# Two-layer network: attention, state-space and gated branches with Strassen matrix products

A Trainium2 kernel in Tile, and a series of changes to it. Each change is traced through the code, then its result is given.

The kernel keeps nearly all working data in one 152 KB-per-partition `arena` tile, and `A32`, `A16`, `HL` and `COMB` name byte ranges of it that are reused as buffers die. The large matrix products run on the tensor engine with fp16 hi/lo splits, either as seven Strassen products per column pair (`pair_products`) or directly (`first_pair`, `linear2`, `mm_tok`). `do` only collects closures in `units`; the closing loop runs them in order and, before each run that has a `prep`, also prepares the weights of the next unit that has one. Work tiles come from slot pools (`q2` 12, `whi` and `wlo` 9, `raw` 3, `bank` and `aux` 4 each), and DRAM tiles such as `xdr` and `xdr2` hold the residual stream. Semaphores are generated from the recorded accesses, so each read follows the latest earlier write of the same bytes in code order.

## The inputs

The reference program's inputs, by name, type and shape:

~~~text
x: float32 [1, 1024, 1024]
norm_mix_pre: float32 [1, 1024]
norm_mix_post: float32 [1, 1024]
norm_mlp_pre: float32 [1, 1024]
norm_mlp_post: float32 [1, 1024]
w_in: float32 [1, 1024, 3328]
rel_bias: float32 [32, 8]
sinks: float32 [1, 8]
lam_re: float32 [1, 32, 64]
lam_im: float32 [1, 32, 64]
log_dt: float32 [1, 32]
b_re: float32 [1, 32, 64, 16]
b_im: float32 [1, 32, 64, 16]
c_re: float32 [1, 32, 16, 64]
c_im: float32 [1, 32, 16, 64]
d_skip: float32 [1, 512]
w_glu: float32 [1, 512, 512]
w_attn_branch: float32 [1, 512, 1024]
w_ssm_branch: float32 [1, 512, 1024]
w_out: float32 [1, 1024, 1024]
w_ff_in: float32 [1, 1024, 4096]
w_ff_out: float32 [1, 4096, 1024]
norm_g_2: float32 [1, 1024]
w_in_2: float32 [1, 1024, 7680]
ln_g_2: float32 [1, 512]
ln_b_2: float32 [1, 512]
w_s_2: float32 [1, 8, 128, 128]
b_s_2: float32 [1, 8, 128]
conv_w_2: float32 [1, 3, 512]
conv_b_2: float32 [1, 512]
w_pool_2: float32 [1, 4, 128, 128]
pool_scale_2: float32 [1, 512]
w_pa_2: float32 [1, 512, 1024]
w_pb_2: float32 [1, 512, 1024]
w_pc_2: float32 [1, 512, 1024]
w_o_2: float32 [1, 1024, 1024]
final_g_2: float32 [1024]
~~~

## The kernel

This version passes the check below. Parts that the changes do not touch are left out, as marked.

~~~python
from contextlib import ExitStack
import numpy as np
import concourse.bass as bass
import concourse.tile as tile
from concourse import mybir
from concourse._compat import with_exitstack
from concourse.masks import make_identity
F32 = mybir.dt.float32
F16 = mybir.dt.float16
I32 = mybir.dt.int32
AF = mybir.ActivationFunctionType
ALU = mybir.AluOpType
P = 128
T = 1024
D = 1024
H = 512
NT = T // P
KB = 1024
NEG = -1e30
SW = 256.0
SH = 8.0
SA = 16.0
SR = 4.0
SB = 0.125
UNH = 1.0 / (SW * SH)
MAGIC = 12582912.0
LOG2E = 1.4426950408889634
LN2_HI = 0.693145751953125
LN2_LO = 1.42860682030941723e-6
PIO2_1 = 1.5703125
PIO2_2 = float(np.floor((np.pi / 2 - 1.5703125) * 2.0**22) / 2.0**22)
PIO2_3 = float(np.pi / 2 - 1.5703125 - PIO2_2)
POOLW = (2, 4, 8, 16)
TOK = (0, 4, 1, 5, 2, 6, 3, 7)
P1, P6, P5, P7, P2, P4, P3 = range(7)
@with_exitstack
def kernel_body(ctx: ExitStack, tc: tile.TileContext, I: dict, out: bass.AP, dbg=None):
    nc = tc.nc
    dbg = dbg or {}
    pa = ctx.enter_context(tc.tile_pool(name="arena", bufs=1))
    pw = ctx.enter_context(tc.tile_pool(name="work", bufs=1))
    psm = ctx.enter_context(tc.tile_pool(name="small", bufs=1))
    pps = ctx.enter_context(tc.tile_pool(name="ps", bufs=8, space=bass.MemoryType.PSUM))
    pdr = ctx.enter_context(tc.tile_pool(name="dram", bufs=1, space=bass.MemoryType.DRAM))
    R = 152
    NW, NQ = 9, 12
    arena = pa.tile([P, R * KB // 4], F32, tag="arena", name="arena")
    arena16 = arena.bitcast(F16)
    def A32(kb, n):
        o = int(kb * KB) // 4
        return arena[:, o:o + n]
    def A16(kb, n):
        o = int(kb * KB) // 2
        return arena16[:, o:o + n]
    def HL(kb, nch):
        n = nch * T
        hi = A16(kb, n).rearrange("p (k t) -> p k t", k=nch)
        lo = A16(kb + 2 * nch, n).rearrange("p (k t) -> p k t", k=nch)
        return hi, lo
    def COMB(kb):
        n = 7 * 4 * H
        hi = A16(kb, n).rearrange("p (i k t) -> p i k t", i=7, k=4)
        lo = A16(kb + 28, n).rearrange("p (i k t) -> p i k t", i=7, k=4)
        return hi, lo
    uid = [0]
    def nm(s):
        uid[0] += 1
        return f"{s}_{uid[0]}"
    def q2(name, n=H):
        t = pw.tile([P, H], F32, tag="q2", name=nm(name), bufs=NQ)
        return t if n == H else t[:, 0:n]
    def bank(name):
        return pps.tile([P, H], F32, tag="bank", name=nm(name), bufs=4)
    def aux(name):
        return pps.tile([P, H], F32, tag="aux", name=nm(name), bufs=4)
    units = []
    def do(run, prep=None):
        units.append([prep, run])
        return run
    ready = [0]
    def prepare(n):
        for pre in [u[0] for u in units if u[0]][ready[0]:n]:
            pre()
        ready[0] = max(ready[0], n)
    def small(shape, tag, bufs=1, dt=F32):
        return psm.tile(list(shape), dt, tag=tag, name=nm(tag), bufs=bufs)
    TS, STT, TT = nc.vector.tensor_scalar, nc.vector.scalar_tensor_tensor, nc.vector.tensor_tensor
    ACT = nc.scalar.activation
    MM = nc.tensor.matmul
    ident = small([P, P], "ident")
    make_identity(nc, ident)
    mhalf = small([P, 1], "mhalf")
    nc.vector.memset(mhalf, -0.5)
    def dump(name, ap):
        if name in dbg:
            nc.sync.dma_start(out=dbg[name], in_=ap)
    def split(hi, lo, src, scale):
        ACT(hi, src, AF.Copy, scale=scale)
        STT(lo, src, scale, hi, ALU.mult, ALU.subtract)
    def bcast_row(dst, src):
        nc.sync.dma_start(out=dst, in_=src.partition_broadcast(P))
    def load_k(W, rows, c0):
        raw = pw.tile([P, 4, 256], F32, tag="raw", name=nm("raw"), bufs=3)
        nc.sync.dma_start(out=raw, in_=rows(W)[:, :, c0:c0 + 256])
        return raw
    def hl_tile():
        return tuple(pw.tile([P, 4, P], F16, tag=n, name=nm(n), bufs=NW) for n in ("whi", "wlo"))
    def prep(W, c0, rows):
        r0, r1 = load_k(W, rows[0], c0), load_k(W, rows[1], c0)
        b11, b12 = r0[:, :, 0:P], r0[:, :, P:2 * P]
        b21, b22 = r1[:, :, 0:P], r1[:, :, P:2 * P]
        ws = [None] * 7
        def put(i, src):
            ws[i] = hl_tile()
            split(*ws[i], src, SW)
        def diff(a, b):
            t = q2("tw").rearrange("p (k n) -> p k n", k=4)
            TT(t, a, b, ALU.subtract)
            return t
        put(P1, b11)
        t1 = diff(b12, b11)
        t2 = diff(b22, t1)
        put(P6, t2)
        put(P5, t1)
        put(P7, diff(b22, b12))
        put(P2, b21)
        put(P4, diff(b21, t2))
        put(P3, b22)
        return ws
    def rows_of(h):
        return lambda W: W.rearrange("(h k p) n -> h p k n", h=2, p=P)[h]
    HALVES = (rows_of(0), rows_of(1))
    def pair_products(ws, act, cb, scale, dest=None, cols=(0, H), view=None):
        n = cols[1] - cols[0]
        sl = slice(*cols)
        vw = view or (lambda a: a)
        b1, b2, b3 = bank("b1"), bank("b2"), bank("b3")
        def prod(i, b, first):
            whi, wlo = ws[i]
            for k in range(4):
                MM(b[:, 0:n], whi[:, k], act[0][:, i, k, sl], start=(first and k == 0), stop=False, skip_group_check=not first)
                MM(b[:, 0:n], whi[:, k], act[1][:, i, k, sl], start=False, stop=False, skip_group_check=not first)
                MM(b[:, 0:n], wlo[:, k], act[0][:, i, k, sl], start=False, stop=(k == 3), skip_group_check=not first)
        o1, o2, o3 = b1[:, 0:n], b2[:, 0:n], b3[:, 0:n]
        def place(c, s):
            if dest is None:
                t = q2("c", n)
                return t, t
            d = dest(c, s, sl)
            return d, d
        prod(P1, b1, True)
        p1s = q2("p1", n)
        ACT(p1s, o1, AF.Copy, scale=scale)
        prod(P6, b2, True)
        u2 = q2("u2", n)
        STT(u2, o2, scale, p1s, ALU.mult, ALU.add)
        prod(P5, b3, True)
        prod(P7, b2, False)
        u3 = q2("u3", n)
        STT(u3, o2, scale, p1s, ALU.mult, ALU.add)
        d, r = place(1, 1)
        STT(d, vw(o3), scale, vw(u3), ALU.mult, ALU.add)
        cb(1, 1, r, 1.0)
        prod(P2, b1, False)
        if dest is None:
            cb(0, 0, o1, scale)
        else:
            d, r = place(0, 0)
            ACT(d, vw(o1), AF.Copy, scale=scale)
            cb(0, 0, r, 1.0)
        prod(P4, b2, False)
        d, r = place(0, 1)
        STT(d, vw(o2), scale, vw(p1s), ALU.mult, ALU.add)
        cb(0, 1, r, 1.0)
        prod(P3, b3, False)
        d, r = place(1, 0)
        STT(d, vw(o3), scale, vw(u2), ALU.mult, ALU.add)
        cb(1, 0, r, 1.0)
    def nothing(c, s, ap, scale):
        pass
    def strassen(W, c0, act, cb, scale, **kw):
        st = {}
        do(lambda: pair_products(st["ws"], act, cb, scale, **kw), lambda: st.update(ws=prep(W, c0, HALVES)))
    def linear2(W, c0, act, cb, scale):
        ws = []
        def prepare():
            raw = load_k(W, lambda w: w.rearrange("(k p) n -> p k n", p=P), c0)
            for c in range(2):
                ws.append(hl_tile())
                split(*ws[c], raw[:, :, c * P:(c + 1) * P], SW)
        def run():
            for c in range(2):
                hi, lo = ws[c]
                bs = [bank("pl") for _ in range(2)]
                for k in range(4):
                    for w, a in ((hi, act[0]), (hi, act[1]), (lo, act[0])):
                        for s in range(2):
                            MM(bs[s], w[:, k], a[:, k, s * H:(s + 1) * H], start=(k == 0 and w is hi and a is act[0]),
                               stop=(k == 3 and w is lo))
                for s in range(2):
                    cb(c, s, bs[s], scale)
        do(run, prepare)
    def first_pair(W, c0, C, a21, cb, scale):
        ws = []
        def prepare():
            for h in range(2):
                raw = load_k(W, HALVES[h], c0)
                for c in range(2):
                    w = hl_tile()
                    split(*w, raw[:, :, c * P:(c + 1) * P], SW)
                    ws.append(w)
        def run():
            for s in range(2):
                for c in range(2):
                    b = bank("pq")
                    for k in range(8):
                        hi, lo = ws[2 * (k // 4) + c]
                        if s == 1 and k < 4:
                            ahi, alo = (a21.mov(i, k) for i in range(2))
                        else:
                            i = (P1, P2)[k // 4] if s == 0 else P4
                            ahi, alo = C[0][:, i, k % 4, :], C[1][:, i, k % 4, :]
                        for w, a in ((hi, ahi), (hi, alo), (lo, ahi)):
                            o = b if len(a.shape) == 2 else b.rearrange("p (a b) -> p a b", a=a.shape[1])
                            MM(o, w[:, k % 4], a, start=(k == 0 and w is hi and a is ahi), stop=(k == 7 and w is lo))
                    cb(c, s, b, scale)
        do(run, prepare)
    def load_w_row(W, row, hi, lo):
        raw = pw.tile([P, D], F32, tag="raw", name=nm("raw"), bufs=3)
        nc.sync.dma_start(out=raw, in_=W[row:row + P, :])
        split(hi, lo, raw, SW)
    def mm_tok(bs, acts, ws, t):
        tk = slice(t * P, (t + 1) * P)
        nk = len(ws)
        for k in range(nk):
            (ahi, alo), (whi, wlo) = acts[k], ws[k]
            for a, w in ((ahi, whi), (ahi, wlo), (alo, whi)):
                for s in range(2):
                    MM(bs[s], a[:, tk], w[:, s * H:(s + 1) * H], start=(k == 0 and a is ahi and w is whi),
                       stop=(k == nk - 1 and a is alo))
    def rstd(ss, n, eps):
        v = small([P, 1], "rs_v", 3)
        if ss.shape[1] == 2:
            TT(v, ss[:, 0:1], ss[:, 1:2], ALU.add)
            TS(v, v, 1.0 / n, eps, ALU.mult, ALU.add)
        else:
            TS(v, ss, 1.0 / n, eps, ALU.mult, ALU.add)
        r = small([P, 1], "rs_r", 3)
        nc.gpsimd.tensor_tensor(r, v, mhalf, ALU.pow)
        return r
    def sumsq(srcs, junks):
        ss = small([P, 2], "ss", 3)
        for i in range(2):
            ACT(junks[i], srcs[i], AF.Square, accum_out=ss[:, i:i + 1])
        return ss
    def norm_halves(xs, gs):
        hs = [q2("hn") for _ in range(2)]
        rs = rstd(sumsq(xs, hs), D, 1e-6)
        for i in range(2):
            STT(hs[i], xs[i], rs, gs[i], ALU.mult, ALU.mult)
        return hs
    def tr4(src):
        b = aux("tr")
        for k in range(4):
            nc.tensor.transpose(b[:, k * P:(k + 1) * P], src[:, k * P:(k + 1) * P], ident)
        return b
    v4 = lambda a: a.rearrange("p (k q) -> p k q", k=4)
    class Flat:
        def __init__(self, kb):
            self.a = [A16(kb + 4 * i, 4 * H).rearrange("p (k t) -> p k t", k=4) for i in range(2)]
        def put(self, t):
            return [a[:, :, (t - 4) * P:(t - 3) * P] for a in self.a]
        def mov(self, i, k):
            return self.a[i][:, k, :]
    def put_T(hs, t, C, a21, keep, later=False):
        sl = slice((t % 4) * P, (t % 4 + 1) * P)
        def put(i, src):
            split(C[0][:, i, :, sl], C[1][:, i, :, sl], v4(src), SH)
        x1, x2 = tr4(hs[0]), tr4(hs[1])
        if t < 4:
            put(P1, x1)
            ACT(keep(0, t), v4(x1), AF.Copy)
            put(P2, x2)
            ACT(keep(1, t), v4(x2), AF.Copy)
            return
        split(*a21.put(t), v4(x1), SH)
        if later:
            ACT(keep(2, t), v4(x1), AF.Copy)
            put(P4, x2)
            ACT(keep(3, t), v4(x2), AF.Copy)
            return
        c21 = q2("a21")
        ACT(c21, x1, AF.Copy)
        put(P4, x2)
        s1, s2 = q2("s1"), q2("s2")
        TT(s1, x2, c21, ALU.add)
        TT(v4(s2), v4(s1), keep(0, t - 4), ALU.subtract)
        TT(v4(c21), keep(0, t - 4), v4(c21), ALU.subtract)
        put(P6, s2)
        put(P5, s1)
        put(P7, c21)
        TT(v4(s2), keep(1, t - 4), v4(s2), ALU.subtract)
        put(P3, s2)
    def sums_later(C, K):
        def put(i, src):
            split(C[0][:, i], C[1][:, i], src, SH)
        a11, a12, a21, a22 = K
        TT(a22, a21, a22, ALU.add)
        TT(a21, a11, a21, ALU.subtract)
        TT(a11, a22, a11, ALU.subtract)
        put(P6, a11)
        put(P5, a22)
        put(P7, a21)
        TT(a12, a12, a11, ALU.subtract)
        put(P3, a12)
    def halves(a):
        return [a[:, 0:H], a[:, H:2 * H]]
    x = I["x"].rearrange("b s d -> (b s) d")
    w_in = I["w_in"][0]
    hC = COMB(0)
    a21_1 = Flat(144)
    g_pre = A32(140, D)
    K32 = [A32(92 + 8 * q, 4 * H).rearrange("p (k t) -> p k t", k=4) for q in range(4)]
    @do
    def _():
        for t in range(NT):
            xs = [q2("x") for _ in range(2)]
            for i in range(2):
                nc.sync.dma_start(out=xs[i], in_=x[t * P:(t + 1) * P, i * H:(i + 1) * H])
            if t == 0:
                nc.gpsimd.dma_start(out=g_pre, in_=I["norm_mix_pre"][0].partition_broadcast(P))
            if t == 1:
                prepare(1)
            put_T(norm_halves(xs, halves(g_pre)), t, hC, a21_1,
                  lambda q, t: K32[q][:, :, (t % 4) * P:(t % 4 + 1) * P], later=True)
    q_t = A32(56, 4 * T).rearrange("p (c t) -> p c t", c=4)
    kk = A32(72, 2 * T).rearrange("p (a t) -> p a t", a=2)
    vtok = A32(80, NT * P).rearrange("p (n f) -> p n f", n=NT)
    vT = A32(136, T)
    def cb_kv(c, s, ap, scale):
        ACT((kk[:, 0], vT)[c][:, s * H:(s + 1) * H], ap, AF.Copy, scale=scale)
    def cb_q0(c, s, ap, scale):
        ACT(q_t[:, c, s * H:(s + 1) * H], ap, AF.Copy, scale=scale)
    first_pair(w_in, 512, hC, a21_1, cb_kv, UNH)
    first_pair(w_in, 0, hC, a21_1, cb_q0, UNH * 0.125)
    bias_t = A32(84, 8 * 256).rearrange("p (h s) -> p h s", h=8)
    sink = small([P, 8], "sink")
    @do
    def _():
        nc.vector.tensor_copy(kk[0:64, 1, :], kk[64:128, 0, :])
        nc.vector.tensor_copy(kk[64:128, 1, :], kk[0:64, 0, :])
        for i in range(2):
            pt = tr4(vT[:, i * H:(i + 1) * H])
            nc.vector.tensor_copy(vtok[:, 4 * i:4 * i + 4, :], pt.rearrange("p (n f) -> p n f", n=4))
        sums_later(hC, K32)
    strassen(w_in, 256, hC, nothing, UNH * 0.125, dest=lambda c, s, sl: q_t[:, 2 + c, s * H:(s + 1) * H])
    @do
    def _():
        relb = small([33, 8], "relb")
        nc.vector.memset(relb, 1.0)
        nc.gpsimd.dma_start(out=relb[0:32, :], in_=I["rel_bias"])
        hot = A32(92, 384)[0:33, :]
        nc.gpsimd.dma_start(out=hot, in_=I["onehot"])
        relrep = A32(94, 8 * P)[0:33, :].rearrange("p (h m) -> p h m", h=8)
        nc.vector.tensor_copy(relrep, relb.unsqueeze(2).to_broadcast([33, 8, P]))
        vrow = A32(108, 8 * 384).rearrange("p (h i) -> p h i", h=8)
        for h in range(8):
            pb = aux("pbias")
            MM(pb[:, 0:384], relrep[:, h, :], hot, start=True, stop=True)
            nc.scalar.copy(vrow[:, h, :], pb[:, 0:384])
        bdr = pdr.tile([P, 8 * 384], F32, tag="bdr", name="bdr")
        nc.gpsimd.dma_start(out=bdr, in_=vrow.rearrange("p h i -> p (h i)"))
        skew = bass.AP(bdr.tensor, bdr.offset + 127, [[8 * 384 - 1, P], [384, 8], [1, 256]])
        nc.gpsimd.dma_start(out=bias_t, in_=skew)
        nc.gpsimd.dma_start(out=sink, in_=I["sinks"][0].partition_broadcast(P))
    G, PS_, C = 32, 64, 16
    NP = G // 2
    Bf = A32(124, 512).rearrange("p (i r c) -> p i r c", i=2, r=NP)
    CT = A32(126, 512).rearrange("p (i r c) -> p i r c", i=2, r=NP)
# ... lines 380 to 386 left out
    def tmp(n):
        a = A32(toff[0], n)
        toff[0] += n * 4 / KB
        assert toff[0] <= 108
        return a
    def cmul(outr, outi, ar, ai, br, bi, t1, t2, neg_i=False):
        TT(t1, ar, br, ALU.mult)
        TT(t2, ai, bi, ALU.mult)
        TT(outr, t1, t2, ALU.subtract)
        TT(t1, ar, bi, ALU.mult)
        TT(t2, ai, br, ALU.mult)
        if neg_i:
            STT(outi, t1, -1.0, t2, ALU.mult, ALU.subtract)
        else:
            TT(outi, t1, t2, ALU.add)
    @do
    def _():
        L16 = tmp(3 * P)[0:16, :].rearrange("p (i m) -> p i m", i=3)
        nc.gpsimd.dma_start(out=L16[:, 0, :], in_=I["lam_re"][0].rearrange("(r a) p -> r (a p)", a=2))
        nc.gpsimd.dma_start(out=L16[:, 1, :], in_=I["lam_im"][0].rearrange("(r a) p -> r (a p)", a=2))
        ldt = small([16, 2], "ldt")
        nc.gpsimd.dma_start(out=ldt, in_=I["log_dt"][0].rearrange("(r a) -> r a", a=2))
        nc.vector.tensor_copy(L16[:, 2, :].rearrange("p (a q) -> p a q", a=2), ldt.unsqueeze(2).to_broadcast([16, 2, 64]))
        plp = aux("plp")
        for i in range(3):
            nc.tensor.transpose(plp[:, i * 16:(i + 1) * 16], L16[:, i, :], ident[0:16, 0:16])
# ... lines 413 to 415 left out
        def EXP(dst, src, n):
# ... lines 417 to 420 left out
            TS(t, xc, LOG2E, MAGIC, ALU.mult, ALU.add)
            TS(k, t, -MAGIC, None, ALU.add)
            STT(r, k, -LN2_HI, xc, ALU.mult, ALU.add)
            STT(r, k, -LN2_LO, r, ALU.mult, ALU.add)
            TS(p, r, 1.0 / 5040, None, ALU.mult)
            for c in (1.0 / 720, 1.0 / 120, 1.0 / 24, 1.0 / 6, 0.5, 1.0):
                STT(p, p, c, r, ALU.add, ALU.mult)
# ... lines 428 to 571 left out
    def _():
        for n in range(NT + 1):
            if n < NT:
                attend(n)
            if n:
                values(n - 1)
    udr = pdr.tile([512, T], F32, tag="udr", name="udr")
    zdr = pdr.tile([512, T], F32, tag="zdr", name="zdr")
# ... lines 580 to 585 left out
        def _(u0=u0):
            for c in range(2):
                nc.sync.dma_start(out=udr[(u0 + c) * P:(u0 + c + 1) * P, :], in_=us[c])
    xo = [56.0]
    def xa(n):
        a = A32(xo[0], n)
        xo[0] += n * 4 / KB
        assert xo[0] <= 108, xo[0]
        return a
# ... lines 595 to 597 left out
    CA = xa(2 * 4 * 9 * 16).rearrange("p (i r d c) -> p i r d c", i=2, r=4, d=9)
    Gt = xa(1024).rearrange("p (i r d c) -> p i r d c", i=2, r=4, d=8)
    Vt = Gt.rearrange("p i r d c -> p i r (d c)")
    GT = xa(1024).rearrange("p (i r m) -> p i r m", i=2, r=4)
# ... lines 602 to 621 left out
        def abc(a, d):
            return a[:, 0:d, p0:p0 + 4].rearrange("p d r -> p r d").unsqueeze(3).to_broadcast([P, 4, d, C])
        def cbc(a, d):
            return a[:, p0:p0 + 4, :].unsqueeze(2).to_broadcast([P, 4, d, C])
# ... lines 626 to 648 left out
    def ssm_scan(uc):
        U = Ut[:, 8 * uc:8 * uc + 8, :]
        S = [aux("S") for _ in range(2)]
# ... lines 652 to 690 left out
    def _():
        nc.vector.memset(Kt, 0.0)
        uv = udr.rearrange("(g c) (j n) -> j c g n", c=C, j=8)
        for j in range(8):
            nc.sync.dma_start(out=Ut[(7 - j) * C:(8 - j) * C], in_=uv[j])
        for uc in range(4):
            ssm_tables(uc)
            ssm_scan(uc)
    mdr = pdr.tile([D, T], F32, tag="mdr", name="mdr")
    gate = {}
    def cb_gate(c, s, ap, scale):
        th = ap if scale == 1.0 else q2("th")
        ACT(th, ap, AF.Tanh, scale=0.5 if scale == 1.0 else 0.5 * scale)
        gate[c, s] = th
    for c0 in range(0, 8, 2):
        strassen(w_in, 1280 + c0 * P, hC, cb_gate, UNH)
        def cb_attn(c, s, ap, scale, c0=c0):
            th = gate[c, s]
            STT(th, th, 1.0, ap, ALU.add, ALU.mult)
            nc.sync.dma_start(out=mdr[(c0 + c) * P:(c0 + c + 1) * P, s * H:(s + 1) * H], in_=th)
# ... lines 711 to 716 left out
    def _():
        for c in range(4):
            nc.sync.dma_start(out=zf[:, c].rearrange("p j n -> p (j n)"), in_=zdr[c * P:(c + 1) * P, :])
            split(jn(z_hl[0][:, c]), jn(z_hl[1][:, c]), zf[:, c].rearrange("p j n -> p n j"), SA)
    for c0 in range(0, 4, 2):
        def cb_glu(c, s, ap, scale, c0=c0):
            sl = slice(s * H, (s + 1) * H)
            th = q2("thz")
            ACT(th, ap, AF.Tanh, scale=scale)
            v = zf[:, c0 + c, :, s * 64:(s + 1) * 64].rearrange("p j n -> p n j")
            STT(jn(th), jn(th), 1.0, v, ALU.add, ALU.mult)
            split(z2_hl[0][:, c0 + c, sl], z2_hl[1][:, c0 + c, sl], th, 0.5 * SA)
        linear2(I["w_glu"][0], c0 * P, z_hl, cb_glu, 0.5 / (SW * SA))
    m_hl = HL(56, 8)
    def wtile(hi_kb, lo_kb):
        return A16(hi_kb, D), A16(lo_kb, D)
    wo = [wtile(88 + 2 * k, (104 + 2 * k) if k < 2 else (124 + 2 * (k - 2))) for k in range(8)]
    for c0 in range(0, 8, 2):
        strassen(w_in, 2304 + c0 * P, hC, cb_gate, UNH)
        def cb_ssm(c, s, ap, scale, c0=c0):
            sl = slice(s * H, (s + 1) * H)
            ma = q2("ma")
            nc.sync.dma_start(out=ma, in_=mdr[(c0 + c) * P:(c0 + c + 1) * P, sl])
            th = gate[c, s]
            STT(th, th, 1.0, ap, ALU.add, ALU.mult)
            TT(th, th, ma, ALU.add)
            split(m_hl[0][:, c0 + c, sl], m_hl[1][:, c0 + c, sl], th, 0.5 / SW)
        linear2(I["w_ssm_branch"][0], c0 * P, z2_hl, cb_ssm, 1.0)
        @do
        def _(c0=c0):
            for k in (c0, c0 + 1):
                load_w_row(I["w_out"][0], k * P, *wo[k])
    g_post, g_mlp = A32(136, D), A32(140, D)
    xdr = pdr.tile([T, D], F32, tag="xdr", name="xdr")
    xdr2 = pdr.tile([T, D], F32, tag="xdr2", name="xdr2")
# ... lines 752 to 756 left out
    def _():
        bcast_row(g_post, I["norm_mix_post"][0])
        bcast_row(g_mlp, I["norm_mlp_pre"][0])
        hs = {}
        for t in range(NT + 1):
            if t < NT:
                rows = slice(t * P, (t + 1) * P)
                ps = [bank("po") for _ in range(2)]
                mm_tok(ps, m_k, wo, t)
                xs = [q2("xr") for _ in range(2)]
                for i in range(2):
                    nc.sync.dma_start(out=xs[i], in_=x[rows, i * H:(i + 1) * H])
                ys = [q2("y") for _ in range(2)]
                rs = rstd(sumsq(ps, ys), D, 1e-6 * (SW * SA) ** 2)
                for i in range(2):
                    STT(ys[i], ps[i], rs, halves(g_post)[i], ALU.mult, ALU.mult)
                    TT(ys[i], ys[i], xs[i], ALU.add)
                    nc.sync.dma_start(out=xdr[rows, i * H:(i + 1) * H], in_=ys[i])
                    if "x1" in dbg:
                        nc.sync.dma_start(out=dbg["x1"][rows, i * H:(i + 1) * H], in_=ys[i])
                hs[t] = norm_halves(ys, halves(g_mlp))
            if t:
                put_T(hs.pop(t - 1), t - 1, h2C, a21_2, lambda q, t: keep2[q][:, :, t * P:(t + 1) * P])
    facc = A32(112, NT * D).rearrange("p (t n) -> p t n", t=NT)
    r2 = [HL(56 + 8 * (j % 3 if j < 15 else 3), 2) for j in range(16)]
    FFU = 1.0 / (SW * SR)
    def cb_ff(j):
        def cb(c, s, ap, scale):
            r = ap
            if scale != 1.0:
                r = q2("r")
                ACT(r, ap, AF.Relu, scale=scale)
            STT(r, r, 0.0, r, ALU.max, ALU.mult)
            hi, lo = (a[:, c, s * H:(s + 1) * H] for a in r2[j])
            ACT(hi, r, AF.Copy)
            TT(lo, r, hi, ALU.subtract)
        return cb
    def ff_in(j):
        strassen(I["w_ff_in"][0], j * 256, h2C, cb_ff(j), UNH * 2.0)
    def acts_of(pairs):
        return [(r2[j][0][:, c], r2[j][1][:, c]) for j in pairs for c in range(2)]
    def w_rows(ws, row, ks):
        @do
        def _():
            for k in ks:
                load_w_row(I["w_ff_out"][0], row + k * P, *ws[k])
    def ff_out(g, ws):
        @do
        def _():
            acts = acts_of((2 * g, 2 * g + 1))
            for t in range(NT):
                ps = [bank("pf") for _ in range(2)]
                mm_tok(ps, acts, ws, t)
                for s in range(2):
                    fs = facc[:, t, s * H:(s + 1) * H]
                    if g == 0:
                        nc.scalar.copy(fs, ps[s])
                    else:
                        TT(fs, fs, ps[s], ALU.add)
    first_pair(I["w_ff_in"][0], 0, h2C, a21_2, cb_ff(0), UNH * 2.0)
    wg = [[wtile((80, 96)[g % 2] + 2 * k, (88, 104)[g % 2] + 2 * k) for k in range(4)] for g in range(6)]
    wl = [wtile(88 + 2 * k, 100 + 2 * k) for k in range(6)] + [wtile(144, 146), wtile(148, 150)]
    ff_in(1)
    for g in range(6):
        w_rows(wg[g], g * 512, range(2))
        if g < 5:
# ... lines 823 to 825 left out
            ff_in(2 * g + 3)
        else:
            w_rows(wg[g], g * 512, range(2, 4))
            ff_in(12)
# ... lines 830 to 835 left out
            w_rows(wl, 3072, range(6, 8))
    h3C = COMB(0)
    cut = lambda kb: A32(kb, 8 * 256).rearrange("p (s e) -> p s e", e=256)[:, :, 192:256]
    v2 = lambda a: a.rearrange("p (s e) -> p s e", e=64)
    g_fpost = [cut(4), cut(32)]
    g_n2 = [cut(20), cut(48)]
    keep3 = lambda q, t: facc[:, t, q * H:(q + 1) * H].rearrange("p (k c) -> p k c", k=4)
    class InFacc:
        a = [A16(128, 4 * 4 * H).rearrange("p (t h k c) -> p h t k c", t=4, h=4, k=4)[:, i] for i in range(2)]
        def put(self, t):
            return [a[:, t - 4] for a in self.a]
        def mov(self, i, k):
            return self.a[i][:, :, k, :]
    a21_3 = InFacc()
    @do
    def _():
        for gs, n_ in ((g_fpost, "norm_mlp_post"), (g_n2, "norm_g_2")):
            for h in range(2):
                src = I[n_][0, h * H:(h + 1) * H]
                nc.sync.dma_start(out=gs[h], in_=src.rearrange("(s e) -> s e", e=64).partition_broadcast(P))
        acts = acts_of(range(12, 16))
        hs = {}
        for t in range(NT + 1):
            if t < NT:
                rows = slice(t * P, (t + 1) * P)
                ps = [bank("pf") for _ in range(2)]
                mm_tok(ps, acts, wl, t)
                xs = [q2("xr") for _ in range(2)]
                fs = [facc[:, t, s * H:(s + 1) * H] for s in range(2)]
                for s in range(2):
                    nc.sync.dma_start(out=xs[s], in_=xdr[rows, s * H:(s + 1) * H])
                    TT(fs[s], fs[s], ps[s], ALU.add)
                hn = [q2("hn") for _ in range(2)]
                rs = rstd(sumsq(fs, hn), D, 1e-6 * (SW * SR) ** 2)
                for s in range(2):
                    STT(v2(fs[s]), v2(fs[s]), rs, g_fpost[s], ALU.mult, ALU.mult)
                    TT(xs[s], fs[s], xs[s], ALU.add)
                    nc.sync.dma_start(out=xdr2[rows, s * H:(s + 1) * H], in_=xs[s])
                    if "x2" in dbg:
                        nc.sync.dma_start(out=dbg["x2"][rows, s * H:(s + 1) * H], in_=xs[s])
                rs = rstd(sumsq(xs, hn), D, 1e-6)
                for s in range(2):
                    STT(v2(hn[s]), v2(xs[s]), rs, g_n2[s], ALU.mult, ALU.mult)
                hs[t] = hn
            if t:
                put_T(hs.pop(t - 1), t - 1, h3C, a21_3, keep3)
    w2 = I["w_in_2"][0]
    br_a, br_b, br_c = HL(56, 4), HL(72, 4), HL(88, 4)
    vg = A32(104, 4 * T).rearrange("p (c t) -> p c t", c=4)
    vln = A32(120, 8 * 512).rearrange("p (n f) -> p n f", n=8)
    ua = A32(88, 4 * T).rearrange("p (c t) -> p c t", c=4)
    xb = vg
    yc = A32(120, 4 * T).rearrange("p (c t) -> p c t", c=4)
    wmT = A32(136, 8 * P).rearrange("p (g t) -> p g t", g=8)
    bsb = A32(140, 512).rearrange("p (c t) -> p c t", c=4)
    lng, lnb = A32(142, 512), A32(144, 512)
    wpool = A32(146, 512).rearrange("p (g d) -> p g d", g=4)
    cols = small([P, 20], "cols")
    inv = small([P, 16], "inv")
    def into(buf, c0):
        return lambda c, s, sl: buf[:, c0 + c, s * H + sl.start:s * H + sl.stop]
    def cb_act(buf, c0, func):
        def cb(c, s, ap, scale):
            ACT(buf[:, c0 + c, s * H:(s + 1) * H], ap, func, scale=scale)
        return cb
    first_pair(w2, 512, h3C, a21_3, cb_act(vg, 0, AF.Gelu_apprx_tanh), UNH)
    @do
    def _():
        for c in range(4):
            for a in range(2):
                nc.gpsimd.dma_start(out=bsb[a * 64:(a + 1) * 64, c, :], in_=I["b_s_2"][0, 2 * c + a].partition_broadcast(64))
        nc.gpsimd.dma_start(out=lng, in_=I["ln_g_2"][0].partition_broadcast(P))
        nc.gpsimd.dma_start(out=lnb, in_=I["ln_b_2"][0].partition_broadcast(P))
        nc.gpsimd.dma_start(out=wpool, in_=I["w_pool_2"][0].rearrange("g c d -> c g d"))
        for i in range(2):
            wsr = q2("wsr").rearrange("p (g s) -> p g s", g=4)
            nc.gpsimd.dma_start(out=wsr, in_=I["w_s_2"][0, 4 * i:4 * i + 4].rearrange("g t s -> t g s"))
            nc.gpsimd.affine_select(out=wsr, in_=wsr, pattern=[[0, 4], [-1, P]], compare_op=ALU.is_ge, fill=0.0, base=0,
                                    channel_multiplier=1)
            pt = tr4(wsr.rearrange("p g s -> p (g s)"))
            nc.vector.tensor_copy(wmT[:, 4 * i:4 * i + 4, :], pt.rearrange("p (g t) -> p g t", g=4))
        cols_r = q2("cols_r")[0:20, 0:P]
        nc.gpsimd.dma_start(out=cols_r[0:12, :], in_=I["conv_w_2"][0].rearrange("k (c p) -> (k c) p", p=P))
        nc.gpsimd.dma_start(out=cols_r[12:16, :], in_=I["conv_b_2"][0].rearrange("(c p) -> c p", p=P))
        nc.gpsimd.dma_start(out=cols_r[16:20, :], in_=I["pool_scale_2"][0].rearrange("(c p) -> c p", p=P))
        pcl = aux("pcl")
        nc.tensor.transpose(pcl[:, 0:20], cols_r, ident[0:20, 0:20])
        nc.vector.tensor_copy(cols, pcl[:, 0:20])
        for i in range(16):
            nc.vector.memset(inv[:, i:i + 1], 1.0 / (i + 1))
    strassen(w2, 768, h3C, cb_act(vg, 2, AF.Gelu_apprx_tanh), UNH)
    @do
    def _():
        for n in range(NT):
            pt = aux("pvl")
            for c in range(4):
                nc.tensor.transpose(pt[:, c * P:(c + 1) * P], vg[:, c, n * P:(n + 1) * P], ident)
            st = small([P, 6], "bnst", 2)
            nc.vector.bn_stats(st, pt)
            mv = small([P, 2], "bnmv", 2)
            nc.vector.bn_aggr(mv, st)
            rs = rstd(mv[:, 1:2], 1.0, 1e-5)
            y = vln[:, n, :]
            TS(y, pt, mv[:, 0:1], rs, ALU.subtract, ALU.mult)
            TT(y, y, lng, ALU.mult)
            TT(y, y, lnb, ALU.add)
    for c0 in (0, 2):
        strassen(w2, c0 * P, h3C, cb_act(ua, c0, AF.Gelu_apprx_tanh), UNH)
    @do
    def _():
        for c in range(4):
            for hf in range(2):
                pt = aux("psg")
                for k in range(4):
                    n = 4 * hf + k
                    for a in range(2):
                        g = 2 * c + a
                        MM(pt[a * 64:(a + 1) * 64, k * P:(k + 1) * P], vln[:, n, g * 64:(g + 1) * 64], wmT[:, g, :],
                           start=True, stop=True)
                sg = q2("sg")
                sv = sg.rearrange("p (n t) -> p n t", n=4)
                TT(sv, pt.rearrange("p (n t) -> p n t", n=4), bsb[:, c, :].unsqueeze(1).to_broadcast([P, 4, P]), ALU.add)
                dst = ua[:, c, hf * H:(hf + 1) * H]
                TT(dst, dst, sg, ALU.mult)
    def cb_silu(buf, br, c0):
        def cb(c, s, ap, scale):
            sl = slice(s * H, (s + 1) * H)
            b = buf[:, c0 + c, sl]
            th = q2("ths")
            ACT(th, ap, AF.Tanh, scale=0.5 * scale)
            STT(th, th, 1.0, ap, ALU.add, ALU.mult)
            TT(th, th, b, ALU.mult)
            split(br[0][:, c0 + c, sl], br[1][:, c0 + c, sl], th, 0.5 * scale * SB)
        return cb
    for c0 in (0, 2):
        strassen(w2, 1024 + c0 * P, h3C, cb_silu(ua, br_a, c0), UNH)
    for c0 in (0, 2):
        strassen(w2, 1536 + c0 * P, h3C, nothing, UNH, dest=into(xb, c0))
    def cb_mul(buf, c0):
        def cb(c, s, ap, scale):
            b = buf[:, c0 + c, s * H:(s + 1) * H]
            STT(b, ap, scale, b, ALU.mult, ALU.mult)
        return cb
    yb = A32(88, 4 * T).rearrange("p (c t) -> p c t", c=4)
    for c0 in (0, 2):
        strassen(w2, 2560 + c0 * P, h3C, cb_mul(xb, c0), UNH)
        @do
        def _(c0=c0):
            for c in (c0, c0 + 1):
                y, o = xb[:, c, :], yb[:, c, :]
                TS(o, y, cols[:, 8 + c:9 + c], cols[:, 12 + c:13 + c], ALU.mult, ALU.add)
                STT(o[:, 1:], y[:, :T - 1], cols[:, 4 + c:5 + c], o[:, 1:], ALU.mult, ALU.add)
                STT(o[:, 2:], y[:, :T - 2], cols[:, c:c + 1], o[:, 2:], ALU.mult, ALU.add)
    for c0 in (0, 2):
        strassen(w2, 2048 + c0 * P, h3C, cb_mul(yb, c0), UNH)
    for c0 in (0, 2):
        strassen(w2, 3072 + c0 * P, h3C, cb_silu(yb, br_b, c0), UNH)
    wsum = [A32(104 + 4 * i, T) for i in range(4)]
    for c0 in (0, 2):
        strassen(w2, 3584 + c0 * P, h3C, nothing, UNH, dest=lambda c, s, sl: wsum[c][:, s * H:(s + 1) * H])
        @do
        def _(c0=c0):
            for c in (c0, c0 + 1):
                w = POOLW[c]
                xc = wsum[c - c0]
                cur, m = xc, 1
                while m < w:
                    nx = wsum[3] if cur is wsum[2] else wsum[2]
                    TT(nx[:, m:], cur[:, m:], cur[:, :T - m], ALU.add)
                    nc.vector.tensor_copy(nx[:, 0:m], cur[:, 0:m])
                    cur, m = nx, 2 * m
                pl = yc[:, c, :]
                STT(pl[:, w:], cur[:, w:], 1.0 / w, xc[:, w:], ALU.mult, ALU.subtract)
                TT(cur[:, 0:w], cur[:, 0:w], inv[:, 0:w], ALU.mult)
                TT(pl[:, 0:w], cur[:, 0:w], xc[:, 0:w], ALU.subtract)
                for s in range(2):
                    pp = aux("pp")
                    sl = slice(H * s, H * s + H)
                    MM(pp, wpool[:, c, :], pl[:, sl], start=True, stop=True)
                    ACT(pl[:, sl], pp, AF.Copy, scale=cols[:, 16 + c:17 + c])
    for c0 in (0, 2):
        strassen(w2, 4096 + c0 * P, h3C, cb_silu(yc, br_c, c0), UNH)
    m2 = HL(104, 8)
    mac = [[A32(136 + 4 * c + 2 * s, H) for s in range(2)] for c in range(2)]
    br = (br_a, br_b, br_c)
    wb = (I["w_pa_2"][0], I["w_pb_2"][0], I["w_pc_2"][0])
    for c0 in range(0, 8, 2):
        for i in range(3):
            strassen(w2, 4608 + i * D + c0 * P, h3C, cb_gate, UNH)
            def cb_p(c, s, ap, scale, i=i, c0=c0):
                th, m = gate[c, s], mac[c][s]
                if i == 0:
                    STT(m, th, 1.0, ap, ALU.add, ALU.mult)
                else:
                    STT(th, th, 1.0, ap, ALU.add, ALU.mult)
                    TT(m, th, m, ALU.add)
                if i == 2:
                    sl = slice(s * H, (s + 1) * H)
                    split(m2[0][:, c0 + c, sl], m2[1][:, c0 + c, sl], m, 0.5 / SW)
            linear2(wb[i], c0 * P, br[i], cb_p, 1.0)
    wo2 = [wtile(144 + 4 * k, 146 + 4 * k) for k in range(2)] + [wtile(4 * k, 4 * k + 2) for k in range(6)]
    g_fin = A32(56, D)
    m2_k = [(m2[0][:, k], m2[1][:, k]) for k in range(8)]
    @do
    def _():
        for k in range(8):
            load_w_row(I["w_o_2"][0], k * P, *wo2[k])
        bcast_row(g_fin, I["final_g_2"])
        for t in range(NT):
            rows = slice(t * P, (t + 1) * P)
            ps = [bank("pw") for _ in range(2)]
            mm_tok(ps, m2_k, wo2, t)
            xs = [q2("xr") for _ in range(2)]
            for s in range(2):
                nc.sync.dma_start(out=xs[s], in_=xdr2[rows, s * H:(s + 1) * H])
                STT(xs[s], ps[s], 1.0 / (SW * SB), xs[s], ALU.mult, ALU.add)
            hs = norm_halves(xs, halves(g_fin))
            for s in range(2):
                nc.sync.dma_start(out=out[rows, s * H:(s + 1) * H], in_=hs[s])
    for pre, run in units:
        if pre is not None:
            prepare(2 + [u[1] for u in units if u[0]].index(run))
        run()
def _onehot():
    i = np.arange(384)
    dist = 255 - i
    ok = (dist >= 0) & (dist < 128)
    d = np.maximum(dist, 0)
    df = np.maximum(d, 1).astype(np.float32)
    large = 16 + (np.log(df / np.float32(16)) / np.float32(np.log(128 / 16)) * np.float32(16)).astype(np.int32)
    b = np.where(d < 16, d, np.minimum(large, 31))
    m = np.zeros((33, 384), np.float32)
    m[b[ok], i[ok]] = 1.0
    m[32, ~ok] = NEG
    return m
_INS = [
    "x", "norm_mix_pre", "norm_mix_post", "norm_mlp_pre", "norm_mlp_post", "w_in", "rel_bias", "sinks", "lam_re",
    "lam_im", "log_dt", "b_re", "b_im", "c_re", "c_im", "d_skip", "w_glu", "w_attn_branch", "w_ssm_branch", "w_out",
    "w_ff_in", "w_ff_out", "norm_g_2", "w_in_2", "ln_g_2", "ln_b_2", "w_s_2", "b_s_2", "conv_w_2", "conv_b_2",
    "w_pool_2", "pool_scale_2", "w_pa_2", "w_pb_2", "w_pc_2", "w_o_2", "final_g_2",
]
_OUTS = [((1, T, D), "float32")]
def kernel(**inputs):
    import concourse.bacc as _bacc
    from concourse.bass_utils import run_bass_kernel_spmd as _run
    nc = _bacc.Bacc("TRN2", target_bir_lowering=False, num_devices=1)
    arrays, args = {}, {}
    host = {name: inputs[name] for name in _INS}
    host["onehot"] = _onehot()
    for name, a in host.items():
        a = np.ascontiguousarray(a)
        arrays[f"in_{name}_dram"] = a
        args[name] = nc.dram_tensor(f"in_{name}_dram", a.shape, mybir.dt.from_np(a.dtype), kind="ExternalInput").ap()
    shape, dtype = _OUTS[0]
    o = nc.dram_tensor("out_0_dram", shape, mybir.dt.from_np(np.dtype(dtype)), kind="ExternalOutput").ap()
# ... lines 1091 to 1095 left out
~~~

## The check

Each version is built for the chip and then run in the instruction-level simulator with its race detector on. The run must end, and the outputs must be finite and agree with the reference within bounds. A version can fail by a data race (a PSUM bank conflict among them), a semaphore race, a deadlock, NaN or inf, wrong values, a read of memory that it has not written, or a refusal by the build. The simulator fills memory that was never written with NaN and refuses most reads of bytes that still belong to an earlier tile. Tile gives a tile its slot at its first write; tiles of one tag take their slots in the order in which the code first writes them, while other ready work may be reordered; a deadlock over slots is found when the kernel is built.

## Change 1, to the kernel above

~~~diff
--- before.py
+++ after.py
@@ -892,13 +892,6 @@
     wpool = A32(146, 512).rearrange("p (g d) -> p g d", g=4)
     cols = small([P, 20], "cols")
     inv = small([P, 16], "inv")
-    def into(buf, c0):
-        return lambda c, s, sl: buf[:, c0 + c, s * H + sl.start:s * H + sl.stop]
-    def cb_act(buf, c0, func):
-        def cb(c, s, ap, scale):
-            ACT(buf[:, c0 + c, s * H:(s + 1) * H], ap, func, scale=scale)
-        return cb
-    first_pair(w2, 512, h3C, a21_3, cb_act(vg, 0, AF.Gelu_apprx_tanh), UNH)
     @do
     def _():
         for c in range(4):
@@ -923,6 +916,13 @@
         nc.vector.tensor_copy(cols, pcl[:, 0:20])
         for i in range(16):
             nc.vector.memset(inv[:, i:i + 1], 1.0 / (i + 1))
+    def into(buf, c0):
+        return lambda c, s, sl: buf[:, c0 + c, s * H + sl.start:s * H + sl.stop]
+    def cb_act(buf, c0, func):
+        def cb(c, s, ap, scale):
+            ACT(buf[:, c0 + c, s * H:(s + 1) * H], ap, func, scale=scale)
+        return cb
+    first_pair(w2, 512, h3C, a21_3, cb_act(vg, 0, AF.Gelu_apprx_tanh), UNH)
     strassen(w2, 768, h3C, cb_act(vg, 2, AF.Gelu_apprx_tanh), UNH)
     @do
     def _():
@@ -1033,18 +1033,18 @@
                     sl = slice(s * H, (s + 1) * H)
                     split(m2[0][:, c0 + c, sl], m2[1][:, c0 + c, sl], m, 0.5 / SW)
             linear2(wb[i], c0 * P, br[i], cb_p, 1.0)
-    wo2 = [wtile(144 + 4 * k, 146 + 4 * k) for k in range(2)] + [wtile(4 * k, 4 * k + 2) for k in range(6)]
+    wo = [wtile(144 + 4 * k, 146 + 4 * k) for k in range(2)] + [wtile(4 * k, 4 * k + 2) for k in range(6)]
     g_fin = A32(56, D)
-    m2_k = [(m2[0][:, k], m2[1][:, k]) for k in range(8)]
+    m_k = [(m2[0][:, k], m2[1][:, k]) for k in range(8)]
     @do
     def _():
         for k in range(8):
-            load_w_row(I["w_o_2"][0], k * P, *wo2[k])
+            load_w_row(I["w_o_2"][0], k * P, *wo[k])
         bcast_row(g_fin, I["final_g_2"])
         for t in range(NT):
             rows = slice(t * P, (t + 1) * P)
             ps = [bank("pw") for _ in range(2)]
-            mm_tok(ps, m2_k, wo2, t)
+            mm_tok(ps, m_k, wo, t)
             xs = [q2("xr") for _ in range(2)]
             for s in range(2):
                 nc.sync.dma_start(out=xs[s], in_=xdr2[rows, s * H:(s + 1) * H])
~~~

The change places the second layer's setup unit ahead of its `first_pair` and renames the final unit's `wo2` and `m2_k` to `wo` and `m_k`. Two things are to be checked: whether earlier units deferred by `do` still see their own `wo` and `m_k` when they run, and whether `a21_3` keeps what `put_T` wrote, despite `wmT` and `bsb`, until `first_pair` has read it.

`do` only appends to `units`; every `run` executes in the closing loop `for pre, run in units:`, after the last assignment in `kernel_body`. `def _(c0=c0):` binds `c0` but not `wo`, so the first layer's units read the final `wo` and `m_k`. `cb_ssm` splits its result into `m_hl = HL(56, 8)`, 56-88 KB, while `m_k` now names `m2 = HL(104, 8)`, 104-136 KB.

The first layer's `mm_tok` loads its first stationary block from 104 KB, which this layer uses as fp32 storage: `K32[1]` spans 100-108 KB and `xa` hands out `A32` views up to 108. Read as fp16, low halves of fp32 words are arbitrary bits, and about one pattern in 32 is NaN. NaN enters the PE array as weights. The rebound `wo` also puts `w_out` rows over `hC`, but those are finite.

`a21_3` covers 128-144 KB. The setup unit writes `wmT` (136-140 KB) and `bsb` (140-142 KB) before `first_pair` reads there. This second fault lies in the second layer, so the first layer's `mm_tok` breaks first.

Verdict: it produces NaN or inf.

Result: the version produced NaN or inf.

~~~text
NonfiniteError: the PE array's copy of I-4536's weights has 235 nan elements, 1.434326171875%
~~~

## Change 2, to the kernel above

~~~diff
--- before.py
+++ after.py
@@ -181,7 +181,7 @@
     def strassen(W, c0, act, cb, scale, **kw):
         st = {}
         do(lambda: pair_products(st["ws"], act, cb, scale, **kw), lambda: st.update(ws=prep(W, c0, HALVES)))
-    def linear2(W, c0, act, cb, scale):
+    def linear2(W, c0, act, cb, scale, early=None):
         ws = []
         def prepare():
             raw = load_k(W, lambda w: w.rearrange("(k p) n -> p k n", p=P), c0)
@@ -189,6 +189,8 @@
                 ws.append(hl_tile())
                 split(*ws[c], raw[:, :, c * P:(c + 1) * P], SW)
         def run():
+            if early:
+                early()
             for c in range(2):
                 hi, lo = ws[c]
                 bs = [bank("pl") for _ in range(2)]
@@ -325,10 +327,11 @@
     def _():
         for t in range(NT):
             xs = [q2("x") for _ in range(2)]
-            for i in range(2):
-                nc.sync.dma_start(out=xs[i], in_=x[t * P:(t + 1) * P, i * H:(i + 1) * H])
+            with tc.high_priority():
+                for i in range(2):
+                    nc.sync.dma_start(out=xs[i], in_=x[t * P:(t + 1) * P, i * H:(i + 1) * H])
             if t == 0:
-                nc.gpsimd.dma_start(out=g_pre, in_=I["norm_mix_pre"][0].partition_broadcast(P))
+                nc.sync.dma_start(out=g_pre, in_=I["norm_mix_pre"][0].partition_broadcast(P))
             if t == 1:
                 prepare(1)
             put_T(norm_halves(xs, halves(g_pre)), t, hC, a21_1,
~~~

The change adds an `early` hook to `linear2`, puts the first unit's `x` loads under `tc.high_priority()`, and issues the `g_pre` load from `nc.sync`. Two things are to be checked: whether the prioritised `xs` loads still take `q2` slots in an order that leaves every `hn` tile a slot, and whether the `g_pre` load is complete before `norm_halves` reads it.

Each trip makes four `q2` tiles: two `xs`, then the two `hn` of `norm_halves`. With `later=True`, `put_T` never reaches `c21`, and `prepare(1)` fills only `raw`, `whi` and `wlo`. So 32 tiles pass through `NQ` = 12 slots, three trips deep. First writes within a tag keep code order, so priority cannot move a later trip's `xs` ahead of an earlier trip's `hn`. The thirteenth tile, an `xs` of trip 3, waits for readers in trip 0 (`sumsq`, `STT`, transposes), which need no later tile. No circle forms.

The `g_pre` load is traced before trip 0's `norm_halves`, so the `STT` reading `gs[i]` depends on that write and waits for its semaphore. The Trainium skill's DMA page states that the full 16 means all data landed, for SP as for GpSimd, so queue order carries no weight for the data. The `xs` load of trip 3 needs a slot whose release depends, through that `STT`, on the `g_pre` load, so an order that keeps the dependencies issues `g_pre` first on the shared queue. The load is fp32 to fp32 with a repeated source, which needs no GpSimd feature. `g_pre` at 140-144 KB ends where `a21_1` begins. Each printed `linear2` call leaves `early` at `None`.

Verdict: it passes the check.

Result: the version passed the check.

## Change 3, to the kernel above

~~~diff
--- before.py
+++ after.py
@@ -923,6 +923,13 @@
         nc.vector.tensor_copy(cols, pcl[:, 0:20])
         for i in range(16):
             nc.vector.memset(inv[:, i:i + 1], 1.0 / (i + 1))
+    def into(buf, c0):
+        return lambda c, s, sl: buf[:, c0 + c, s * H + sl.start:s * H + sl.stop]
+    def cb_act(buf, c0, func):
+        def cb(c, s, ap, scale):
+            ACT(buf[:, c0 + c, s * H:(s + 1) * H], ap, func, scale=scale)
+        return cb
+    first_pair(w2, 512, h3C, a21_3, cb_act(vg, 0, AF.Gelu_apprx_tanh), UNH)
     strassen(w2, 768, h3C, cb_act(vg, 2, AF.Gelu_apprx_tanh), UNH)
     @do
     def _():
~~~

The change repeats `into`, `cb_act` and the `first_pair` call on `w2` column 512 after the setup unit, keeping the earlier copy. Two things are to be checked: whether `a21_3` still holds what `put_T` wrote when the second `first_pair` reads it, after the writes to `wmT` and `bsb`, and whether the additional prepared weights fit the `whi`, `wlo` and `raw` slots without a deadlock.

`a21_3` is `A16(128, 4 * 4 * H)`, 128-144 KB: four token blocks of 4 KB, hi in the first KB and lo in the second. Block 6 starts at 136 KB, block 7 at 140 KB. The setup unit writes `wmT` to 136-140 KB and `bsb` to 140-142 KB. Units run in list order, so the earlier `first_pair` reads before these writes and the repeated one after them.

In the repeated run, the moving operand at s = 0 comes only from `h3C`. At s = 1, c = 0, k = 0 the first product streams `a21_3.mov(0, 0)`, whose last two 128-column blocks are `wmT[:, 0, 0:64]` and `bsb[:, 0, 0:64]`, fp32 words seen as fp16 pairs. About one low half in 32 is an fp16 NaN, and each `bsb` word repeats over 64 partitions. NaN enters the matmul from the arena.

The slots hold. Two `first_pair` weight sets need 4 + 4 of `NW` = 9; with `strassen` it is 4 + 7, and the last two wait only for products over weights already written. Each `raw` slot is freed by its own splits and, in `prep`, its `diff` reads.

Verdict: it produces NaN or inf.

Result: the version produced NaN or inf.

~~~text
NonfiniteError: arena_69 has 375 nan elements, 0.57220458984375%
~~~

## Change 4, to the kernel above

~~~diff
--- before.py
+++ after.py
@@ -1039,12 +1039,12 @@
     @do
     def _():
         for k in range(8):
-            load_w_row(I["w_o_2"][0], k * P, *wo2[k])
+            load_w_row(I["w_o_2"][0], k * P, *wo[k])
         bcast_row(g_fin, I["final_g_2"])
         for t in range(NT):
             rows = slice(t * P, (t + 1) * P)
             ps = [bank("pw") for _ in range(2)]
-            mm_tok(ps, m2_k, wo2, t)
+            mm_tok(ps, m_k, wo, t)
             xs = [q2("xr") for _ in range(2)]
             for s in range(2):
                 nc.sync.dma_start(out=xs[s], in_=xdr2[rows, s * H:(s + 1) * H])
~~~

The change makes the final unit load `w_o_2` into `wo` and multiply `m_k` by `wo`, in place of `wo2` and `m2_k`. Two things are to be checked: whether the arena bytes named by `m_k` hold the final mixed activations that `cb_p` writes to `m2`, and whether the writes to `wo` and `g_fin` leave intact every operand that `mm_tok` reads.

In the first layer `mm_tok(ps, m_k, wo, t)` consumes what `cb_ssm` splits into `m_hl = HL(56, 8)`, so `m_k` names 56-88 KB, with hi row 0 at 56-58 KB. In the second layer `cb_p` splits its result into `m2 = HL(104, 8)`, 104-136 KB. Bytes 56-88 there belong to `br_a` and `br_b`, so the operand holds branch values and not the mixed activations.

`wo` occupies 88-108 KB and 124-136 KB. Its loads miss 56-88 KB, and `g_fin` misses `wo`, so the moving operand is intact. But `g_fin = A32(56, D)` covers 56-60 KB, and `bcast_row(g_fin, I["final_g_2"])` precedes the token loop. At t = 0, k = 0 the first stationary block, `a[:, tk]` of hi row 0, is 256 bytes: the first 64 fp32 words of `g_fin` read as fp16. About one low half in 32 is an fp16 NaN, and the broadcast repeats it on all 128 partitions.

The weights of the first matmul therefore carry NaN. The stale `br_a` and `br_b` values are a second fault, finite fp16, read as hi rows 2 to 7 and as the lo rows.

Verdict: it produces NaN or inf.

Result: the version produced NaN or inf.

~~~text
NonfiniteError: the PE array's copy of I-15719's weights has 512 nan elements, 3.125%
~~~
